# A change to a kernel

A Trainium2 kernel in raw Bass. Each change is traced through the code before it is run; then its result is given, and at the end why.

## The inputs

From the reference program:

~~~python
D_MODEL = 1024
BATCH = 1
SEQ = 256
DEPTH = 4
CHUNK = 64
N_MIXERS = 3
EPS = 1e-6
N_FOX = (DEPTH + 2) // 3
N_S5 = (DEPTH + 1) // 3
N_POOL = DEPTH // 3
FOX_HEADS = 16
FOX_HEAD_DIM = D_MODEL // FOX_HEADS
Q_BLOCK = 128
FOX_IN = 3 * D_MODEL + FOX_HEADS
FORGET_BIAS_CENTER = 3.0
S5_GROUP = 16
S5_GROUPS = D_MODEL // S5_GROUP
S5_STATE = 64
S5_DT_MIN = 1e-3
S5_DT_MAX = 1e-1
POOL_WINDOWS = (2, 4, 8, 16)
POOL_GROUPS = len(POOL_WINDOWS)
POOL_WIDTH = D_MODEL // POOL_GROUPS
D_FF = -(-8 * D_MODEL // (3 * 256)) * 256
F32 = jnp.float32
DEPTH_2 = 2
ROPE_BASE = 10000.0
LN_EPS = 1e-5
NEG = -1e30
RET_HEADS = 4
RET_DIM = 64
RET_W = RET_HEADS * RET_DIM
MLA_HEADS = 8
MLA_NOPE = 64
MLA_ROPE = 32
MLA_V = 64
MLA_Q_RANK = 256
MLA_KV_RANK = 128
MLA_W = MLA_HEADS * MLA_V
MLSTM_HEADS = 4
MLSTM_DIM = 64
MLSTM_W = MLSTM_HEADS * MLSTM_DIM
MLSTM_CONV = 4
MIX_W = RET_W + MLA_W + MLSTM_W
D_IN = sum(IN_SIZES)
D_FF_2 = 2816
N_EXPERTS = 8
TOP_K = 2
D_FF_EXPERT = 3584
def setup_inputs(seed=0):
    out = dict(first_inputs(seed))
    for name, value in second_inputs(seed + 1).items():
        if name != "x":
            out[name + "_2"] = value
    return out
def setup_inputs(seed=0):
    import zlib
    import numpy as np
    out = dict(_drawn_inputs(seed))
    spreads = {}
    factors = {'s5_a_re': 62.792,
     'pool_b': 7.781,
     'ret_gn_w_2': 28.514,
     'mla_q_norm_w_2': 8.0,
     'mla_kv_norm_w_2': 8.0,
     'mlstm_conv_b_2': 8.0,
     'mlstm_b_i_2': 8.0,
     'mlstm_gn_w_2': 8.0,
     'ln1_w_2': 3.332,
     'ln1_b_2': 3.355,
     'ln2_w_2': 3.801,
     'ln2_b_2': 3.406}
    for name, (base, spread) in spreads.items():
        noise = np.random.default_rng([zlib.crc32(name.encode()), seed]).standard_normal(out[name].shape)
        drawn = base * np.exp(spread * noise) if base else spread * noise
        out[name] = jnp.asarray(drawn.astype(out[name].dtype))
    for name, factor in factors.items():
        out[name] = (out[name] * factor).astype(out[name].dtype)
    return out
~~~

## The kernel

This version passes the check below. Parts that the changes do not touch are left out, as marked.

~~~python
from contextlib import ExitStack
import numpy as np
import concourse.bass as bass
from concourse import mybir
P = 128
S = 256
TT = S // P
D = 1024
KD = D // P
DEPTH1 = 4
N_HEADS = 16
HD = 64
# ... lines 13 to 31 left out
CAP = 88
EW = 896
ET = EW // P
ET_A = 4
# ... lines 36 to 54 left out
def constant_table():
# ... lines 56 to 60 left out
    early["fox_mask"] = np.concatenate([diag, np.zeros((P, P)), diag], 1)
    chunk = np.where(q < (k // 64 + 1) * 64, 0.0, NEG)
    late["mla_mask"] = np.concatenate([chunk, np.zeros((P, P)), chunk], 1)
    up = np.where(q >= k, 0.0, NEG)
# ... lines 65 to 96 left out
    behind = np.arange(S)[None, :] - np.arange(S)[:, None]
    for w in WINDOWS:
        mean = np.where((behind >= 0) & (behind < w), 1.0 / np.minimum(tok + 1, w)[None, :], 0.0) - np.eye(S)
# ... lines 100 to 145 left out
    def up(self, name, n=1):
        self.count[name] = self.count.get(name, 0) + n
        return self.value(name)
# ... lines 149 to 151 left out
        reg, adds, before, rounds = self.loops.pop()
# ... lines 153 to 164 left out
def build(nc, inp, table, out):
# ... lines 166 to 168 left out
    with ctx:
# ... lines 170 to 183 left out
        small = sb("small", [P, 256])
# ... lines 185 to 223 left out
        mixT = cv(KD, S)
# ... lines 225 to 367 left out
        act_to_dve = sem("act_result_for_dve")
        dve_to_act = sem("dve_result_for_act")
        dve_to_pe = sem("dve_result_for_pe")
        act_step = sem("act_step_done")
        dve_step = sem("dve_step_done")
# ... lines 373 to 529 left out
        def _(act):
# ... lines 531 to 559 left out
            def rms_scale(ver, squares=xn):
# ... lines 561 to 565 left out
                act.activation(small[:, 4:6], small[:, 0:2], ACT.Sqrt, scale=1.0 / D, bias=eps1).then_inc(act_to_dve, 1)
# ... lines 567 to 580 left out
            def s5_step():
                act.wait_ge(s5_loaded, S5_LOADS)
                act.activation(dt5, dt5, ACT.Exp).then_inc(act_to_dve, 1)
                act.wait_ge(dve_to_act, t.up("dve_to_act"))
                act.activation(mag, t0, ACT.Exp)
                act.activation(t2, t1, ACT.Sin, scale=0.5)
                act.activation(t3, t1, ACT.Sin).then_inc(act_to_dve, 1)
# ... lines 588 to 593 left out
            def fox(j):
# ... lines 595 to 597 left out
                act.activation(f_buf[0:16, 1, :], f_buf[0:16, 1, :], ACT.Ln, bias=one[0:16]).then_inc(act_to_dve, 1)
                if j == 0:
                    s5_step()
                attend(8)
            def attend(pairs):
                for i in range(pairs + 2):
                    if i >= 2:
                        full()
                        drain(act.activation(probT[:, i % 2, :, :], ps[:, 4:6, 0:3 * P], ACT.Copy))
                    if i < pairs:
                        act.wait_ge(dve_to_act, t.up("dve_to_act"))
                        for r in range(2):
                            for q, (a, b) in enumerate(((0, P), (P, 3 * P))):
                                c = 16 + 8 * (i % 2) + 2 * q + r
                                ins = act.activation(pair_prob(i)[:, r, a:b], pair_prob(i)[:, r, a:b], ACT.Exp,
                                                     bias=small[:, c:c + 1], accum_out=small[:, c + 4:c + 5])
                        ins.then_inc(act_to_dve, 1)
            def s5():
# ... lines 616 to 621 left out
                act.activation(cos_n, cos_n, ACT.Identity, scale=-2.0, bias=one).then_inc(act_to_dve, 1)
# ... lines 623 to 626 left out
                def swap(p):
                    full()
                    act.activation(turned_s[0:64, p, :], ps[64:P, 4 + p, :], ACT.Copy)
                    act.activation(turned_s[64:P, p, :], ps[0:64, 4 + p, :], ACT.Copy).then_inc(act_to_dve, 1)
                def other_half(p):
                    act.wait_ge(dve_to_act, t.up("dve_to_act"))
                    act.activation(part_b[0:64, p % 2, :], z_n[64:P, p, :], ACT.Copy)
                    act.activation(part_b[64:P, p % 2, :], z_n[0:64, p, :], ACT.Copy).then_inc(act_to_dve, 1)
# ... lines 635 to 662 left out
                for c in range(2):
                    for i in range(TT):
                        full()
                        act.activation(glu[:, 2 * c + i, :], ps[:, 4 * c + 2 + i, :], ACT.Sigmoid).then_inc(act_to_dve, 1)
# ... lines 667 to 676 left out
            for i in range(TT):
                act.wait_ge(sem_, v - 1 + i)
                then(act.activation(xn[:, i, :], x[:, i, :], ACT.Square, accum_out=small[:, i:i + 1]))
                act.activation(small[:, 4 + i:5 + i], small[:, i:i + 1], ACT.Sqrt, scale=1.0 / D, bias=eps1)\
                   .then_inc(act_to_dve, 1)
            for j in (0, 2):
                full()
                for kk in range(2):
                    k = 2 * j + kk
                    g = VEC_AT["mix_norm_g"] + 2 * KD + k
                    ins = act.activation(mixT[:, k, :], ps[:, j, kk * S:(kk + 1) * S], ACT.Copy, scale=vec[:, g:g + 1])
# ... lines 688 to 694 left out
            def rows_rms(ver):
                sem_, v = x_at(ver)
                for h in range(2):
                    for i in range(TT):
# ... lines 699 to 705 left out
                        else:
                            act.activation(small[:, 4 + i:5 + i], small[:, 38 + i:39 + i], ACT.Sqrt, scale=1.0 / D,
                                           bias=small[:, 36 + i:37 + i]).then_inc(act_to_dve, 1)
            def ln_scale():
                for i in range(TT):
                    act.wait_ge(dve_to_act, t.up("dve_to_act"))
                    act.activation(small[:, 4 + i:5 + i], small[:, 61 + 2 * i:62 + 2 * i], ACT.Sqrt, bias=eps2)\
                       .then_inc(act_to_dve, 1)
# ... lines 714 to 722 left out
            def hybrid(l):
# ... lines 724 to 735 left out
                act.activation(gates[0:4, 2, :], gates[0:4, 2, :], ACT.Ln, bias=one[0:4]).then_inc(act_to_dve, 1)
# ... lines 737 to 751 left out
                act.activation(vec_ml[:, 14:16], vec_ml[:, 10:12], ACT.Sqrt, scale=1.0 / 128, bias=eps2).then_inc(act_to_dve, 1)
# ... lines 753 to 756 left out
                for p in range(2):
# ... lines 758 to 762 left out
                    ins.then_inc(act_to_dve, 1)
# ... lines 764 to 787 left out
                attend(4)
                act.wait_ge(dve_to_act, t.up("dve_to_act"))
                act.activation(vec_ml[:, 32:48], vec_ml[:, 32:48], ACT.Sqrt, scale=1.0 / HD, bias=eps2).then_inc(act_to_dve, 1)
                full()
                for c in range(4):
                    name, dst = ("ret_gn_w_2", c) if c < 2 else ("mlstm_gn_w_2", 4 + c)
                    ins = act.activation(mixT[:, dst, :], ps[:, 4 + c // 2, (c % 2) * S:(c % 2 + 1) * S], ACT.Copy,
# ... lines 795 to 801 left out
            act.activation(xn[:, 0, 0:1], small[:, 0:1], ACT.Copy).then_inc(act_to_dve, 1)
# ... lines 803 to 807 left out
            def moe_pass():
# ... lines 809 to 823 left out
                for e in range(N_EXP):
# ... lines 825 to 829 left out
                    with act.Fori(0, N_ST) as i:
                        t.enter(i, N_ST, {"gate_full": 2})
                        for bank, c0, n in ((0, 0, ET_A), (1, ET_A, ET_B)):
                            act.wait_ge(gate_full, t.up("gate_full"))
                            act.activation(silu_e[:, c0 * CAP:(c0 + n) * CAP], ps[:, bank, 0:n * CAP], ACT.Silu)\
# ... lines 835 to 847 left out
            act.activation(route[:, 9, :, 0:1], route[:, 9, :, 0:1], ACT.Exp).then_inc(act_to_dve, 1)
# ... lines 849 to 891 left out
        def _(pe):
# ... lines 893 to 923 left out
            def to_x(ins, part, bank):
                ins.then_inc(full_dve, 1)
                holder[bank] = (x_part, 4 * t.count["ver"] - 7 + part)
# ... lines 927 to 999 left out
            def ffn(w11, w12, w22, banks=(0, 2, 1, 3), plain=True, beside=None):
# ... lines 1001 to 1007 left out
                for c in range(N_CH):
# ... lines 1009 to 1019 left out
                    def product(bank, at, x_of, w_of):
                        if c < 2 and at == 0:
                            claim(bank)
                        for u in range(2):
                            o = ps[:, bank, at + u * P:at + (u + 1) * P]
# ... lines 1025 to 1059 left out
                for n, cs in enumerate(DOWN_LOADS):
# ... lines 1061 to 1069 left out
                    for which, bank in last_order if last else order:
                        if n == 0 and bank == 0:
                            pe.wait_ge(prods_read, fast0 + N_CH)
                        for q, c in enumerate(cs):
# ... lines 1074 to 1077 left out
                            ins = carry(pe.matmul(ps[:, bank, :], lhsT=lhs, rhs=rhs[:, q, :], start=(n == 0),
                                                  stop=(last and q == len(cs) - 1), skip_group_check=True))
                        if last:
                            ins.then_inc(down_full, 1)
                            if which in (2, 4, 5):
                                part = {2: 0, 4: 1, 5: 3}[which]
                                holder[bank] = (x_part, 4 * t.count["ver"] - 3 + part) if plain else (drained_dve, drained0 + part + 1)
                            else:
                                holder[bank] = (down_read, t.up("down_read"))
# ... lines 1087 to 1125 left out
            def mix_out(waits):
                t.up("ver")
                for c in range(2):
                    slot, w = wslot(512)
                    for i in range(TT):
                        b = 2 * c + i
                        claim(b)
                        to_x(rows(ps[:, b, :], mixT, i, w, 0, 512, waits=waits if b == 0 else ()), b, b)
                    release(slot)
            def fox(j):
# ... lines 1136 to 1156 left out
                def project(i):
                    if i % 4 == 0:
                        parts[:] = [wslot(512)]
                    claim(7)
                    m = (i % 4) * P
                    for a in range(2):
                        if a and i % 4 == 0:
                            parts.append(wslot(512))
                        ins = feats(ps[:, 7, a * S:(a + 1) * S], parts[a][1], m, P, xT)
                        if i % 4 == 3:
                            release(parts[a][0])
                    pair_tk.append(to_dve(ins, 7))
                project(0)
# ... lines 1170 to 1172 left out
                def ahead(i):
                    if i + 1 < 8:
                        project(i + 1)
                    if i < 8:
                        pe.wait_ge(*pair_tk[i])
# ... lines 1178 to 1187 left out
                def mix(part, ks):
# ... lines 1189 to 1194 left out
                    for k in ks:
                        pe.wait_ge(*of_pair[k])
                        ins = carry(pe.matmul(ps[:, b, :], lhsT=mixT[:, k, (part % 2) * P:(part % 2 + 1) * P],
# ... lines 1198 to 1200 left out
                def behind(i):
                    if i >= 7:
                        mix(i - 7, range(min(i - 3, 6)))
                attend(8, scores, lambda i, r, kt: v_rows[:, kt, (2 * i + r) * HD:(2 * i + r + 1) * HD], ahead, behind,
# ... lines 1205 to 1344 left out
            def pool():
# ... lines 1346 to 1365 left out
                for c in range(2):
                    for tk in tks[2 * c:2 * c + 2]:
                        pe.wait_ge(*tk)
                    for i in range(TT):
                        b = 4 + 2 * c + i
                        claim(b)
                        for g in range(2):
                            gi = 2 * c + g
                            ins = rows(ps[:, b, g * S:(g + 1) * S], mixT, i, w[:, 2 * gi:2 * gi + 2, :], 0, S, kt=2, k0=2 * gi)
                        to_x(ins, 2 * c + i, b)
                release(slot)
            def attend(pairs, scores, v_of, ahead=None, behind=None, bank=lambda h: 6 + h % 2, of_pair=None):
                pt = {}
                for i in range(pairs + 3):
                    if ahead:
                        ahead(i)
                    if i < pairs:
                        b0 = 2 * (i % 2)
                        claim(b0, b0 + 1)
                        scores(i, ps[:, b0:b0 + 2, 0:P], 0, P)
                        ins = scores(i, ps[:, b0:b0 + 2, P:3 * P], P, S)
                        to_dve(ins, b0, b0 + 1)
                    if 2 <= i <= pairs + 1:
                        pe.wait_ge(dve_to_pe, t.up("dve_to_pe"))
                        claim(4, 5)
                        for r in range(2):
                            for c in range(3):
                                ins = pe.transpose(ps[:, 4 + r, c * P:(c + 1) * P],
                                                   pair_prob(i - 2)[:, r, c * P:(c + 1) * P], ident)
                        pt[i - 2] = to_act(ins, 4, 5)
                    if i >= 3:
                        h = i - 3
                        pe.wait_ge(*pt[h])
                        b = bank(h)
                        claim(b)
                        outs = [ps[HD * r:HD * r + HD, b, :] for r in range(2)]
                        for r in range(2):
                            pe.matmul(outs[r][:, 0:S], lhsT=v_of(h, r, 0), rhs=probT[:, h % 2, r, 0:S], start=True,
                                      stop=False, skip_group_check=True)
                        for r in range(2):
                            ins = pe.matmul(outs[r][:, P:S], lhsT=v_of(h, r, 1), rhs=probT[:, h % 2, r, S:3 * P],
                                            start=False, stop=True, skip_group_check=True)
                        old_tk, tk = (tk if h else None), to_dve(ins, b)
                        if of_pair is not None:
                            of_pair[h] = tk
                    if behind:
                        behind(i)
                return old_tk, tk
# ... lines 1414 to 1429 left out
            def hybrid(l, waits):
# ... lines 1431 to 1581 left out
                tk2, tk3 = attend(4, scores, lambda i, r, kt: v_mla[:, kt, (2 * i + r) * HD:(2 * i + r + 1) * HD])
                t.up("ver")
                slots = [wslot(512) for _ in range(2)]
                def mix(b, ks, waits=()):
                    w = slots[b // 2][1]
                    for k in ks:
# ... lines 1588 to 1590 left out
                        ins = pe.matmul(ps[:, b, :], lhsT=mixT[:, k, (b % 2) * P:(b % 2 + 1) * P], rhs=w[:, k, 0:512],
# ... lines 1592 to 1615 left out
            def moe_pass(nth):
# ... lines 1617 to 1641 left out
                def sweep(j, kh, b0, frees, full):
# ... lines 1643 to 1645 left out
                    for f in range(ET):
                        w_f = w_pairs[:, :, f // 2, f % 2] if f < ET - 1 else w[:, :, f * P:(f + 1) * P]
                        bank, c0 = b0 + f // ET_A, f % ET_A * CAP
                        for k in range(4):
                            for h in HALVES:
                                ins = pe.matmul(ps[h, bank, c0:c0 + CAP], lhsT=w_f[:, k, h], rhs=xe[:, 4 * kh + k, :],
# ... lines 1652 to 1674 left out
                if nth == 0:
# ... lines 1676 to 1758 left out
        def _(dve):
# ... lines 1760 to 1796 left out
            def weight_sums(c, nth):
                use = FAST_USE[nth + 1] + c
                slot, par = use % RING, (N_CH * (nth + 1) + c) % 2
# ... lines 1800 to 1808 left out
            def down_sums(n, nth):
                use, cs = FAST_USE[nth + 1] + N_CH + n, DOWN_LOADS[n]
# ... lines 1811 to 1815 left out
                t3, t2, t4 = down_sums_at((N_CH * (nth + 1) + 9 + n) % 2, len(cs))
# ... lines 1817 to 1821 left out
            def hidden_sums(g, nth):
                n = min(4, N_CH - 4 * g)
                dve.wait_ge(hid_ready, 1 + N_CH * (nth + 1) + 4 * g + n)
                h = kept(FAST_USE[nth + 1], 4 * g, n).rearrange("p (c f i n) -> p c f i n", c=n, f=2, i=2)
                h11, h12, h21, h22 = h[:, :, 0, 0], h[:, :, 1, 0], h[:, :, 0, 1], h[:, :, 1, 1]
                s1, s2, s4 = (h_sum(i, 4 * g, n) for i in range(3))
                tt = dve.tensor_tensor
                then(tt(s1, h21, h22, ALU.add))
                tt(h21, h11, h21, ALU.subtract)
                then(tt(s2, s1, h11, ALU.subtract))
                tt(s4, h12, s2, ALU.subtract).then_inc(h_ready, 1)
            def scale_diag():
                dve.wait_ge(act_to_dve, t.up("act_to_dve"))
                then(dve.reciprocal(small[:, 6:8], small[:, 4:6]))
                for i in range(TT):
                    ins = dve.tensor_scalar(r_diag[:, i, :], ident, small[:, 6 + i:7 + i], None, ALU.mult)
                ins.then_inc(dve_to_pe, 1)
            def scale_cols(b):
                full()
                dve.wait_ge(drained_dve, drain(dve.tensor_copy(r_cols[:, :], ps[:, b, 0:S])))
            def xT_banks(g):
                for j in (1, 3):
                    full()
                    for kk in range(2):
                        k = 2 * j + kk
                        if g is None:
                            ins = dve.tensor_copy(xT[:, k, :], ps[:, j, kk * S:(kk + 1) * S])
                        else:
                            ins = dve.tensor_scalar(xT[:, k, :], ps[:, j, kk * S:(kk + 1) * S], vec[:, g + k:g + k + 1],
                                                    None, ALU.mult)
                    drain(ins)
            def add_x(o, src, alpha):
                if alpha is None:
                    return dve.tensor_tensor(o, o, src, ALU.add)
                return dve.scalar_tensor_tensor(out=o, in0=o, scalar=alpha, in1=src, op0=ALU.mult, op1=ALU.add)
            r_two = r_cols[:, :].unsqueeze(1).to_broadcast([P, 2, S])
            def two(v):
                return v.rearrange("p (a n) -> p a n", a=2)
            def add_down():
                for h in range(2):
                    for i in range(TT):
                        full()
                        add_x(x[:, i, h * 512:(h + 1) * 512], ps[:, 4 + 2 * i + h, :], None).then_inc(x_part, 1)
            def ffn(nth, alpha=None, beside=None, banks=(0, 2, 1, 3)):
                tt = dve.tensor_tensor
                def prod(bank, n):
                    return ps[:, bank, 2 * P * n:2 * P * (n + 1)].rearrange("p (u n) -> p u n", u=2)
                u2, u3, u4 = (u_sum[:, i] for i in range(3))
                for c in range(N_CH):
                    par = t.count.get("up_full", 0) % 2
                    g, u = gu[:, par, 0, :], gu[:, par, 1, :]
                    bA, bB, bD, bC = banks if c % 2 == 0 else (4, 5, 6, 7)
                    def out(f, i):
                        return gu[:, par, :, f * S + i * P:f * S + (i + 1) * P]
                    if c == 0:
                        weight_sums(1, nth)
                    dve.wait_ge(gate_full, t.count.get("up_full", 0) + 1)
                    then(dve.tensor_copy(u2, prod(bA, 0)))
                    tt(out(0, 0), u2, prod(bD, 0), ALU.add)
                    then(tt(u2, u2, prod(bA, 1), ALU.add))
                    dve.wait_ge(mid_full, t.up("mid_full"))
                    tt(u3, u2, prod(bB, 0), ALU.add)
                    then(tt(u4, u2, prod(bB, 1), ALU.add))
                    tt(out(1, 1), u3, prod(bB, 1), ALU.add)
                    dve.wait_ge(up_full, t.up("up_full"))
                    tt(out(1, 0), u4, prod(bC, 1), ALU.add)
                    tt(out(0, 1), u3, prod(bC, 0), ALU.add).then_inc(prods_read, 1)
                    dve.wait_ge(prods_read, t.up("prods_read"))
                    if c == 0 and alpha is None:
                        scale_cols(7)
                    if c + 2 < N_CH:
                        weight_sums(c + 2, nth)
                    elif nth >= 0:
                        down_sums(c + 2 - N_CH, nth)
                    if alpha is None:
                        tt(two(g), two(g), r_two, ALU.mult).then_inc(gate_scaled, 1)
                        then(tt(two(u), two(u), r_two, ALU.mult))
                    else:
                        signal(gate_scaled, 1)
                    dve.wait_ge(silu_ready, t.up("silu_ready"))
# ... lines 1902 to 1907 stand in the diff
                    return
                for g in (1, 2):
                    hidden_sums(g, nth)
                for n in range(2, len(DOWN_LOADS)):
                    down_sums(n, nth)
                t.up("sums_used", len(DOWN_LOADS) - 1)
                if beside:
                    beside()
                add_products(alpha)
            def add_products(alpha):
                tt = dve.tensor_tensor
                v2, v3 = (gu[:, 0, i, :] for i in range(2))
                quarter = [[x[:, i, h * 512:(h + 1) * 512] for h in range(2)] for i in range(TT)]
                def product_full():
                    dve.wait_ge(down_full, t.up("down_full"))
                def done(ins, i, h):
                    if alpha is None:
                        ins.then_inc(x_part, 1)
                    else:
                        normalise(ins, i, h)
                def read(ins):
                    ins.then_inc(down_read, 1)
                    dve.wait_ge(down_read, t.up("down_read"))
                product_full()
                read(dve.tensor_copy(v2, ps[:, 0, :]))
                then(add_x(quarter[0][0], v2, alpha))
                product_full()
                done(tt(quarter[0][0], quarter[0][0], ps[:, 1, :], ALU.add), 0, 0)
                product_full()
                read(tt(v2, v2, ps[:, 2, :], ALU.add))
                then(add_x(quarter[0][1], v2, alpha))
                product_full()
                read(tt(v3, v2, ps[:, 3, :], ALU.add))
                then(add_x(quarter[1][0], v3, alpha))
                then(add_x(quarter[1][1], v3, alpha))
                product_full()
                done(tt(quarter[1][0], quarter[1][0], ps[:, 4, :], ALU.add), 1, 0)
                product_full()
                read(tt(quarter[0][1], quarter[0][1], ps[:, 5, :], ALU.add))
                product_full()
                done(tt(quarter[0][1], quarter[0][1], ps[:, 6, :], ALU.add), 0, 1)
                done(tt(quarter[1][1], quarter[1][1], ps[:, 6, :], ALU.add), 1, 1)
            def mix_out(alpha=None, banks=(0, 1, 2, 3)):
                for c in range(2):
                    for i in range(TT):
                        full()
                        ins = add_x(x[:, i, c * 512:(c + 1) * 512], ps[:, banks[2 * c + i], :], alpha)
                        if alpha is None:
                            ins.then_inc(x_part, 1)
                        else:
                            normalise(ins, i, c)
            def fox(j):
                raw_xT(VEC_AT["mix_norm_g"] + 3 * j * KD, (0, 1, 2, 3), sums=False)
                scale_diag()
                full()
                scale_cols(6)
                dve.wait_ge(bias_loaded, 96)
                ins = dve.tensor_tensor(f_buf[0:16, 0, :], ps[0:16, 7, 0:S], r_cols[0:16, :], ALU.mult)
                dve.wait_ge(drained_dve, drain(ins))
                dve.tensor_scalar(f_buf[0:16, 0, :], f_buf[0:16, 0, :], heads_b[0:16, j:j + 1], None, ALU.add)\
                   .then_inc(dve_to_act, 1)
                if j == 1:
                    full()
                    drain(dve.tensor_copy(norm_vec[:, :], ps[:, 0, 0:NORM_TOTAL]))
                for c in (1, 0):
                    for i in range(TT):
                        full()
                        drain(dve.tensor_scalar(v_rows[:, i, c * 512:(c + 1) * 512], ps[:, (1 if c else 3) + i, :],
                                                small[:, 6 + i:7 + i], None, ALU.mult))
                dve.wait_ge(act_to_dve, t.up("act_to_dve"))
                then(dve.tensor_scalar(f_buf[0:16, 2, :], f_buf[0:16, 0, :], 0.0, None, ALU.min))
                then(dve.tensor_tensor(f_buf[0:16, 3, :], f_buf[0:16, 1, :], f_buf[0:16, 2, :], ALU.subtract))
                then(dve.memset(negC[:, :], 0.0))
                then(dve.tensor_tensor_scan(negC[0:16, :], cst("ones", 16, 0, 1).to_broadcast([16, S]), f_buf[0:16, 3, :],
                                            0.0, ALU.mult, ALU.add))
                dve.tensor_copy(negC[HD:HD + 16, :], negC[0:16, :]).then_inc(dve_to_pe, 1)
                if j == 0:
                    s5_signs()
                def project(i):
                    full()
                    dve.scalar_tensor_tensor(out=qT[:, i, :], in0=ps[:, 7, 0:S], scalar=HD ** -0.5, in1=r_cols[:, :],
                                             op0=ALU.mult, op1=ALU.mult)
                    drain(dve.tensor_tensor(kT[:, i, :], ps[:, 7, S:2 * S], r_cols[:, :], ALU.mult))
# ... lines 1991 to 2005 stand in the diff
                        ahead(i)
                    if i < pairs:
                        c = 16 + 8 * (i % 2)
                        full()
                        ins = dve.tensor_tensor(pair_prob(i), ps[:, 2 * (i % 2):2 * (i % 2) + 2, 0:3 * P], m, ALU.add)
                        dve.wait_ge(drained_dve, drain(ins))
                        dve.tensor_reduce(small[:, c:c + 2], pair_prob(i)[:, :, 0:P], AX.X, ALU.max, negate=True)
                        dve.tensor_reduce(small[:, c + 2:c + 4], pair_prob(i)[:, :, P:3 * P], AX.X, ALU.max, negate=True)\
                           .then_inc(dve_to_act, 1)
                    if 1 <= i <= pairs:
                        c = 16 + 8 * ((i - 1) % 2) + 4
                        w = pair_prob(i - 1)
                        dve.wait_ge(act_to_dve, t.up("act_to_dve"))
                        then(dve.reciprocal(small[:, c:c + 4], small[:, c:c + 4]))
                        dve.tensor_tensor(w[:, :, 0:P], w[:, :, 0:P],
                                          small[:, c:c + 2].unsqueeze(2).to_broadcast([P, 2, P]), ALU.mult)
                        dve.tensor_tensor(w[:, :, P:3 * P], w[:, :, P:3 * P],
                                          small[:, c + 2:c + 4].unsqueeze(2).to_broadcast([P, 2, S]), ALU.mult)\
                           .then_inc(dve_to_pe, 1)
# ... lines 2025 to 2030 stand in the diff
                then(dve.tensor_scalar(c_in[:, 1, :, 64:P], c_in[:, 0, :, 0:64], -1.0, None, ALU.mult))
                dve.tensor_scalar(c_in[:, 0, :, 64:P], c_in[:, 0, :, 64:P], -1.0, None, ALU.mult).then_inc(c_ready, 1)
            def s5_inputs():
                full()
                dve.tensor_copy(c_T.rearrange("p a k n -> p (a k n)").rearrange("p (b n) -> p b n", b=4), ps[:, 0:4, :])
                ins = dve.tensor_copy(s5p[:, 0:2, :], ps[:, 4, 0:2 * G5].rearrange("p (a g) -> p a g", a=2))
                dve.wait_ge(drained_dve, drain(ins))
            def s5_step(i):
                tt, ts = dve.tensor_tensor, dve.tensor_scalar
                stt = dve.scalar_tensor_tensor
                tmp = v_g[:, 7, :, :, :].rearrange("p j t c -> p (j t) c")
                def wide(v):
                    return v.unsqueeze(2).to_broadcast([P, G5, C5])
                if i == 0:
                    dve.wait_ge(act_to_dve, t.up("act_to_dve"))
                    then(tt(t0, a_re, dt5, ALU.mult))
                    then(tt(t1, a_im, dt5, ALU.mult))
                    then(ts(t2, t1, 1.0 / (2 * np.pi), MAGIC, ALU.mult, ALU.add))
                    then(ts(t2, t2, MAGIC, None, ALU.subtract))
                    then(stt(out=t1, in0=t2, scalar=-TWO_PI_HI, in1=t1, op0=ALU.mult, op1=ALU.add))
                    then(stt(out=t1, in0=t2, scalar=-TWO_PI_LO, in1=t1, op0=ALU.mult, op1=ALU.add))
                    ts(t1, t1, 3.1415925, -3.1415925, ALU.min, ALU.max).then_inc(dve_to_act, 1)
                if i == 1:
                    dve.wait_ge(act_to_dve, t.up("act_to_dve"))
                    then(ts(phi_hi, t1, 4096.0 / (2 * np.pi), MAGIC, ALU.mult, ALU.add))
                    then(ts(phi_hi, phi_hi, MAGIC, 1.0 / 4096, ALU.subtract, ALU.mult))
                    then(stt(out=phi_lo, in0=t1, scalar=1.0 / (2 * np.pi), in1=phi_hi, op0=ALU.mult, op1=ALU.subtract))
                    dve.memset(p_re[:, 0, :], 1.0)
                    dve.memset(p_im[:, 0, :], 0.0)
                    then(tt(t2, t2, t2, ALU.mult))
                    then(ts(t2, t2, -2.0, 1.0, ALU.mult, ALU.add))
                    then(tt(p_re[:, 1, :], mag, t2, ALU.mult))
                    then(tt(p_im[:, 1, :], mag, t3, ALU.mult))
                if i == 2:
                    then(ts(t2, p_re[:, 1, :], 1.0, None, ALU.subtract))
                    then(dve.tensor_copy(t3, p_im[:, 1, :]))
                    then(tt(t0, a_re, a_re, ALU.mult))
                    then(tt(t1, a_im, a_im, ALU.mult))
                    then(tt(t0, t0, t1, ALU.add))
                    then(dve.reciprocal(t0, t0))
                    then(tt(k_re, t2, a_re, ALU.mult))
                    then(tt(t1, t3, a_im, ALU.mult))
                    then(tt(k_re, k_re, t1, ALU.add))
                    then(tt(k_re, k_re, t0, ALU.mult))
                    then(tt(k_im, t3, a_re, ALU.mult))
                    then(tt(t1, t2, a_im, ALU.mult))
                    then(tt(k_im, k_im, t1, ALU.subtract))
                    then(tt(k_im, k_im, t0, ALU.mult))
                if i == 3:
                    then(ts(t2, k_im, cst("half_sign"), None, ALU.mult))
                    then(ts(t3, k_re, cst("half_sign"), -1.0, ALU.mult, ALU.mult))
                    then(dve.memset(b_zip[:, :], 0.0))
                if i == 4:
                    then(tt(bb, wide(k_re), b_own, ALU.mult))
                    then(tt(tmp, wide(t2), b_other, ALU.mult))
                    then(tt(bb, bb, tmp, ALU.add))
                if i == 5:
                    then(tt(bb_turn, wide(k_im), b_own, ALU.mult))
                    then(tt(tmp, wide(t3), b_other, ALU.mult))
                    then(tt(bb_turn, bb_turn, tmp, ALU.add))
                if i == 6:
                    then(tt(mag8, mag, mag, ALU.mult))
                    then(tt(mag8, mag8, mag8, ALU.mult))
                    then(tt(mag8, mag8, mag8, ALU.mult))
                if i >= 6:
                    for n in ((1, 2), (4,))[i - 6]:
                        xr, xi = (v[:, 1:n + 1, :] for v in (p_re, p_im))
                        yr, yi = (v[:, n:n + 1, :].to_broadcast([P, n, G5]) for v in (p_re, p_im))
                        q0, q1 = (p_tmp[:, a, 0:n * G5].rearrange("p (k g) -> p k g", g=G5) for a in range(2))
                        tt(q0, xr, yr, ALU.mult)
                        then(tt(q1, xi, yi, ALU.mult))
                        then(tt(p_re[:, n + 1:2 * n + 1, :], q0, q1, ALU.subtract))
                        tt(q0, xr, yi, ALU.mult)
                        then(tt(q1, xi, yr, ALU.mult))
                        then(tt(p_im[:, n + 1:2 * n + 1, :], q0, q1, ALU.add))
            def s5_maps():
                tt = dve.tensor_tensor
                def input_map(T):
                    gs = slice(T * GPT, (T + 1) * GPT)
                    o = wT[:, T, :, :].rearrange("p j (t c) -> p j t c", c=C5)
                    tmp = v_g[:, 7, :, :, :]
                    pr = p_re[:, 1:CK + 1, gs].rearrange("p t j -> p j t").unsqueeze(3).to_broadcast([P, GPT, CK, C5])
                    pi = p_im[:, 1:CK + 1, gs].rearrange("p t j -> p j t").unsqueeze(3).to_broadcast([P, GPT, CK, C5])
                    tt(o, pr, bb[:, gs, :].unsqueeze(2).to_broadcast([P, GPT, CK, C5]), ALU.mult)
                    then(tt(tmp, pi, bb_turn[:, gs, :].unsqueeze(2).to_broadcast([P, GPT, CK, C5]), ALU.mult))
                    ins = tt(o, o, tmp, ALU.subtract)
                    then(ins)
                    signal(turned_ready, 1)
                def output_map(T):
                    gs = slice(T * GPT, (T + 1) * GPT)
                    o = v_g[:, T, :, :, :]
                    tmp = v_g[:, 7, :, :, :] if T < 7 else bb_turn.rearrange("p (j t) c -> p j t c", t=CK)
                    pr = p_re[:, 0:CK, gs].rearrange("p t j -> p j t").unsqueeze(3).to_broadcast([P, GPT, CK, C5])
                    pi = p_im[:, 0:CK, gs].rearrange("p t j -> p j t").unsqueeze(3).to_broadcast([P, GPT, CK, C5])
                    c0, c1 = (c_T[:, a, T, :].rearrange("p (j c) -> p j c", c=C5).unsqueeze(2).to_broadcast([P, GPT, CK, C5])
                              for a in range(2))
                    tt(o, pr, c0, ALU.mult)
                    then(tt(tmp, pi, c1, ALU.mult))
                    then(tt(o, o, tmp, ALU.add))
                for T in range(8):
                    input_map(T)
                for T in range(8):
                    output_map(T)
                signal(maps_ready, 1)
                d5 = VEC_AT["s5_d"]
                then(tt(d_own, vec[:, d5:d5 + 8].unsqueeze(2).to_broadcast([P, 8, C5]),
                        cst("own_channel").unsqueeze(1).to_broadcast([P, 8, C5]), ALU.mult))
# ... lines 2138 to 2140 left out
            def s5():
# ... lines 2142 to 2174 left out
                dve.wait_ge(act_to_dve, t.up("act_to_dve"))
                def back(p):
                    dve.wait_ge(act_to_dve, t.up("act_to_dve"))
# ... lines 2178 to 2182 left out
                def forth(p):
                    dve.wait_ge(act_to_dve, t.up("act_to_dve"))
# ... lines 2185 to 2215 left out
                for c in range(2):
                    for i in range(TT):
                        full()
                        dve.wait_ge(act_to_dve, t.up("act_to_dve"))
# ... lines 2220 to 2235 left out
            def pool():
                dve.wait_ge(late_loaded, 16)
                for i in range(TT):
                    dve.wait_ge(act_to_dve, t.up("act_to_dve"))
# ... lines 2240 to 2243 left out
                for j in (1, 3):
                    full()
                    for kk in range(2):
                        k = 2 * j + kk
                        g = VEC_AT["mix_norm_g"] + 2 * KD + k
                        ins = dve.tensor_scalar(mixT[:, k, :], ps[:, j, kk * S:(kk + 1) * S], vec[:, g:g + 1], None, ALU.mult)
# ... lines 2250 to 2278 left out
            def normalise(ins, i, h):
                dve.wait_ge(drained_dve, drain(ins))
                then(dve.bn_stats(small[:, 36 + 12 * i + 6 * h:42 + 12 * i + 6 * h], x[:, i, h * 512:(h + 1) * 512]))
                if h:
                    dve.bn_aggr(small[:, 60 + 2 * i:62 + 2 * i], small[:, 36 + 12 * i:48 + 12 * i]).then_inc(dve_to_act, 1)
                    dve.wait_ge(act_to_dve, t.up("act_to_dve"))
# ... lines 2285 to 2287 left out
            def turned_z(base, w, b, l, ver, sums=False):
# ... lines 2289 to 2295 left out
                if sums:
                    dve.wait_ge(drained_dve, t.value("drained_dve"))
                    dve.wait_ge(act_to_dve, t.up("act_to_dve"))
# ... lines 2299 to 2326 left out
            def final_norm():
                for i in range(TT):
                    dve.wait_ge(act_to_dve, t.up("act_to_dve"))
                    then(dve.reciprocal(small[:, 6 + i:7 + i], small[:, 4 + i:5 + i]))
                    dve.tensor_scalar(x[:, i, :], x[:, i, :], small[:, 6 + i:7 + i], None, ALU.mult).then_inc(z_ready, 1)
            def hybrid(l):
# ... lines 2333 to 2360 left out
                dve.wait_ge(act_to_dve, t.up("act_to_dve"))
# ... lines 2362 to 2371 left out
                dve.wait_ge(act_to_dve, t.up("act_to_dve"))
# ... lines 2373 to 2388 left out
                for p, b0 in ((0, 0), (1, 5)):
                    full()
                    dve.wait_ge(act_to_dve, t.up("act_to_dve"))
# ... lines 2392 to 2425 left out
                attend(4, "mla_mask", lambda i: mixT[:, 2 + i, :])
# ... lines 2427 to 2437 left out
                dve.wait_ge(act_to_dve, t.up("act_to_dve"))
# ... lines 2439 to 2454 left out
            def moe_pass(b):
# ... lines 2456 to 2496 left out
                for e in range(N_EXP):
# ... lines 2498 to 2504 left out
                    def hidden():
                        for bank, c0, n in ((2, 0, ET_A), (3, ET_A, ET_B)):
                            dve.wait_ge(silu_ready, t.up("silu_ready"))
                            dve.wait_ge(up_full, t.up("up_full"))
                            dve.tensor_tensor(hid_e[:, c0 * CAP:(c0 + n) * CAP], silu_e[:, c0 * CAP:(c0 + n) * CAP],
                                              ps[:, bank, 0:n * CAP], ALU.mult).then_inc(hid_ready, 1)
# ... lines 2511 to 2525 left out
            def gate_weights():
                dve.wait_ge(act_to_dve, t.up("act_to_dve"))
# ... lines 2528 to 2582 left out
~~~

## The check

Each version is built for the chip and then run in the instruction-level simulator with its race detector on. The run must end, and the outputs must be finite and agree with the reference within bounds. A version can fail by a data race, a semaphore race, a deadlock, NaN or inf, wrong values, a read of memory that it has not written, or a refusal by the build. The simulator fills memory that was never written with NaN and refuses most reads of bytes that still belong to an earlier tile.

## Change 1, to the kernel above

~~~diff
--- before.py
+++ after.py
@@ -1902,6 +1902,8 @@
                     tt(kept(FAST_USE[nth + 1], c), g, u, ALU.mult).then_inc(hid_ready, 1)
                     if c == 5 and nth >= 0:
                         hidden_sums(0, nth)
+                    if c in (3, 6) and nth < 0:
+                        s5_step(5 + c // 3)
                 if nth < 0:
                     beside()
                     add_down()
@@ -1991,15 +1993,16 @@
                 project(0)
                 if j == 0:
                     s5_inputs()
-                def ahead(i):
-                    if i + 1 < 8:
-                        project(i + 1)
-                    if j == 0 and i < 8:
+                if j == 0:
+                    s5_step(0)
+                def behind(i):
+                    if j == 0 and 1 <= i <= 5:
                         s5_step(i)
-                attend(8, "fox_mask", lambda i: mixT[:, i, :], ahead, lambda h: 6)
+                attend(8, "fox_mask", lambda i: mixT[:, i, :], lambda i: project(i + 1) if i + 1 < 8 else None, lambda h: 6,
+                       behind)
                 weight_sums(0, 2 if j else -1)
                 mix_out(banks=(7, 0, 1, 2))
-            def attend(pairs, mask, o_of, ahead=None, bank=lambda h: 6 + h % 2):
+            def attend(pairs, mask, o_of, ahead=None, bank=lambda h: 6 + h % 2, behind=None):
                 m = cst(mask).unsqueeze(1).to_broadcast([P, 2, 3 * P])
                 for i in range(pairs + 3):
                     if ahead:
@@ -2025,6 +2028,8 @@
                     if i >= 3:
                         full()
                         drain(dve.tensor_copy(o_of(i - 3), ps[:, bank(i - 3), 0:S]))
+                    if behind:
+                        behind(i)
             def s5_signs():
                 dve.wait_ge(s5_loaded, S5_LOADS)
                 dve.tensor_scalar(c_in[:, 1, :, 0:64], c_in[:, 0, :, 64:P], -1.0, None, ALU.mult)
~~~

### Trace

1. The diff in order.
 - Hunk 1, DVE `ffn`: with `nth < 0`, `s5_step(5 + c // 3)` runs at c = 3 and c = 6, that is steps 6 and 7 (`mag8`, `p_re`, `p_im`, `p_tmp`).
 - Hunk 2, DVE `fox`: `s5_step(0)` moves out of `ahead` to before `attend`. Steps 1 to 5 move from `ahead(i)` to a new `behind(i)`. Steps 6 and 7 leave `fox`. `ahead` now only calls `project(i + 1)`.
 - Hunk 2 also adds the `behind` parameter to DVE `attend`, after `bank`.
 - Hunk 3: `behind(i)` is called at the end of each trip of `attend`. Semaphores touched by position: `act_to_dve` and `dve_to_act`.

2. Call shapes. The fox call passes `"fox_mask"`, the output lambda, the project lambda, `lambda h: 6`, `behind`, matching `(pairs, mask, o_of, ahead, bank, behind)`. The hybrid call `attend(4, "mla_mask", lambda i: mixT[:, 2 + i, :])` takes defaults, and `if behind:` skips. For j = 1 the new `behind` is not None but does nothing, and `if j == 0` guards step 0. No build fault here.

3. Step 0's new place. ACT in `fox(0)` does `Ln ... .then_inc(act_to_dve, 1)`, then `s5_step()`: `Exp` of `dt5` with an increment, then a wait on `dve_to_act`. Call the count after Ln A. The dt5 Exp makes it A+1.
 DVE waits for A before the `f_buf` work, then runs `project(0)`, `s5_inputs()` and `s5_step(0)`, whose `dve.wait_ge(act_to_dve, t.up("act_to_dve"))` asks for A+1. ACT reaches that Exp needing only `s5_loaded`. Could this hang? ACT's wait on `dve_to_act` follows its own increment, and DVE's increment on the `ts(t1, ...)` line meets it. The `dve_to_act` order on the DVE side is step 0, then pair 0, then pair 1, which matches ACT's order: `s5_step`, then `attend`. No cycle arises.

4. ACT's increments of `act_to_dve` from there, in program order:
 - A+1: Exp of `dt5`.
 - A+2: the second Sin, into `t3`.
 - A+3: the last Exp of pair 0 in `attend`.
 - A+4: the last Exp of pair 1, and so on to A+10 for pair 7.
 ACT's drains of transposes go through `drain`, not this semaphore, on the printed lines.

5. DVE's waits before the change, as baseline. Trip i = 0: `ahead(0)` ran step 0, taking A+1. Trip i = 1: `ahead(1)` ran step 1 first, taking A+2 (Sin), and later in that trip the `if 1 <= i <= pairs` block took A+3, the Exp of pair 0. The values agreed with their producers.

6. DVE's waits after the change. Step 0 takes A+1 before the loop.
 Trip i = 0: `project(1)`, then the scores of pair 0: mask add into `pair_prob(0)`, two `tensor_reduce` into `small[:, 16:20]`, and `.then_inc(dve_to_act, 1)`. The block `1 <= i` is skipped, and `behind(0)` does nothing.
 Trip i = 1: `project(2)`, scores of pair 1 with c = 24, then the normalising block with c = 16 + 8·0 + 4 = 20 and `w = pair_prob(0)`. Its `t.up("act_to_dve")` is the next call after step 0, so it asks for A+2.
 A+2 is the Sin increment. The Exp of pair 0 only increments to A+3. Only afterwards does `behind(1)` call `s5_step(1)`, whose `t.up` asks for A+3, though its data (`mag`, `t2`, `t3`) was ready at A+2.

7. What does the block do once A+2 arrives? `then(dve.reciprocal(small[:, c:c + 4], small[:, c:c + 4]))` reads and writes `small[:, 20:24]`. ACT for pair 0 runs four activations over r and q with `c = 16 + 8 * (i % 2) + 2 * q + r` in 16..19 and `accum_out=small[:, c + 4:c + 5]`, that is columns 20 to 23. The same bytes are involved. The two following `tensor_tensor` lines multiply `w[:, :, 0:P]` and `w[:, :, P:3 * P]` in place, while ACT's Exp reads and writes `pair_prob(0)[:, r, a:b]` in place.

8. Does any other line order pair 0's Exp before this block? In trip 1 DVE has the waits of `project(2)`'s `full()`, the `full()` for pair 1's scores, `drained_dve` on its own add, and A+2. The two `full()` waits are for PE.
 PE in trips 0 and 1 of its `attend` issues projections and scores. Its transposes start at `2 <= i`, behind `dve_to_pe`, which this very block increments. Scores of pair 1 go to banks 2 and 3, scores of pair 0 to banks 0 and 1. Pair 0's banks are drained by DVE, not ACT. ACT first drains a PE result at its own i = 2. So no path from ACT's pair 0 Exp to DVE's reciprocal runs through PE.
 The Trainium skill's overview states that the engines run in parallel and synchronize only through semaphores, and that unsynced concurrent access to the same memory is a hazard. The suspicion therefore stands: ACT's accumulator writes and Exp in place are unordered with DVE's read and write of `small[:, 20:24]` and `pair_prob(0)`.

9. Could the wait itself count as ambiguous, making this a semaphore race? All `act_to_dve` increments printed come from ACT, in order, and ScalarE's queue is strict FIFO by the skill. A+2 is always the Sin. The wait is well defined; it is only met by an earlier producer than the one needed.

10. Later trips. After `behind(1)` takes A+3, trip i = 2 takes A+4, which is pair 1's Exp, the right one. Trip 8 takes A+10, pair 7. Steps 2 to 5 contain no semaphore waits beyond `then`. Thus the total of waits still equals the total of increments, nothing hangs, and only pair 0 is exposed. Its faulty weights also go to PE by the `dve_to_pe` increment.

11. Remaining data of the moved steps. Step 1 at A+3 implies Sin at A+2, so `mag`, `t2`, `t3` are settled. Steps 2 to 5 still run in order after step 1.
 Steps 6 and 7 in `ffn`: c = 3 gives 5 + 1 = 6 with n in (1, 2), and c = 6 gives 7 with n = 4. They need `p_re[:, 1]` from step 1, so the powers are complete in order. `s5_maps` reads them later through callers left out. Whether `mag8` or `p_tmp` share bytes with the feed-forward buffers is decided by lines left out, and no fault is taken from that.

12. Weighing. One certain defect is found: on trip 1 the normalisation of pair 0 waits at A+2 while its producer signals A+3. With ACT still running the two Sin operations and then four Exp operations, DVE can reach the reciprocal early. Non-finite or wrong weights could follow from unwritten or partial sums, but the unordered access comes first and exists on every schedule, since no semaphore joins the two. The forecast is a data race between ACT's pair 0 Exp and DVE's reciprocal or multiplies.

Verdict before the run: it fails with a data race (chance of passing: 3 in 100).

### Result

The version failed with a data race.

~~~text
RaceCondition: Single-core race (core 0)
READ(small) without proper synchronization with prior op WRITE(small) which is Activation instruction #31, but this READ is only synchronized with Activation instructions through #30.
Prior Instruction I-1903 : ACT Activation wait:S[dve_result_for_act]>=3 out=[dt.float32@arena_set+2048:[[27152, 128], [1, 128]], dt.float32@small_set+20:[[256, 128], [1, 1]]] in=[dt.float32@arena_set+2048:[[27152, 128], [1, 128]], dt.float32@small_set+16:[[256, 128], [1, 1]], 1, 0] func=ActivationFunctionType.Exp 
Current Instruction I-15027 : DVE Reciprocal wait:S[act_result_for_dve]>=4 out=[dt.float32@small_set+20:[[256, 128], [1, 4]]] in=[dt.float32@small_set+20:[[256, 128], [1, 4]]]  update:S[dve_step_done]++1
~~~

## Trying a fix

Step 6 found it. The reciprocal's wait of 4 on `act_result_for_dve` is A+2, with A = 2; Activation #31, waiting for `dve_result_for_act` 3, is pair 0's first Exp. Step 1 can take A+2 before trip 1's block; `behind(0)` does so with one shift.

~~~diff
--- before.py
+++ after.py
@@ -1997,6 +1997,6 @@
                     s5_step(0)
                 def behind(i):
-                    if j == 0 and 1 <= i <= 5:
-                        s5_step(i)
+                    if j == 0 and i <= 4:
+                        s5_step(i + 1)
                 attend(8, "fox_mask", lambda i: mixT[:, i, :], lambda i: project(i + 1) if i + 1 < 8 else None, lambda h: 6,
                        behind)
~~~

`behind(0)` takes A+2, the Sin, so pair 0's block takes A+3 and pair 7's A+10. The Sin depends only on step 0, which runs before the loop, so no deadlock follows. Increment A+3 may arrive before the wait for A+2, but follows the Sin's increment, so it is harmless. Steps 1 to 5 keep their order. The remaining risk is storage shared by steps 6 and 7 with feed-forward buffers on left-out lines. Chance of passing: 86 in 100.

The patched version passed the check.

The run confirms that the shifted calls leave the vector engine's waits race-free in the simulator; the patched version was not run on a chip. The patch cures the fault and keeps every step out of `ahead`, but steps 1 to 5 now run just before the projection that each followed before change 1. It gives up one trip of delay: steps 1 to 5 end trips 0 to 4, and the Sin is awaited before `project(2)`. "Depends only on step 0" is false: `act.wait_ge(s5_loaded, S5_LOADS)` also precedes the Sin.

## Why change 1 failed

`act_to_dve` is a counter, so each `t.up("act_to_dve")` on DVE takes the next value in the order in which DVE's code makes the calls. That rule comes from the code. In the kernel before the change, `ahead(1)` ran `s5_step(1)` ahead of the block, which left the block the count of its own Exp.

A chip could be harmed too (not run): the Trainium skill's architecture overview says engines synchronize only through semaphores and calls unsynced access to the same memory a real hazard. DVE could invert unfinished sums and rescale `pair_prob(0)` beneath ACT.

The trace in hindsight. The forecast was right. Step 6 decided it, and step 8 closed off the route through PE.

Step 12 is false in "With ACT still running the two Sin operations": the increment of A+2 sits on the second Sin, so both Sins precede DVE's passage. Of the operations named there, only the four Exps of pair 0 can be outstanding.

The result settles the doubt of step 8: no other line orders the pair. Step 11 left open whether `mag8` or `p_tmp` share bytes with the feed-forward buffers, on left-out lines. The patched version keeps steps 6 and 7 in `ffn` and passed the simulator.

To carry over. When code holding a wait on a shared counting semaphore is moved past another wait on the same semaphore, renumber the waits in the consumer's new order and check that each asks for at least the increment of its own producer, and for none that depends on the consumer's later work. Equal totals do not show that each wait meets its own producer.
